# Two-layer trunk: spatial gating, gated convolution, latent attention, output projections

A Trainium2 kernel in Tile, and a series of changes to it. Each change is traced through the code, then its result is given.

For each of two layers the kernel keeps the activations as split high and low `F32R` parts in 128-partition tiles and multiplies weight blocks by them with three matmuls per product. Most projections go through `pair`, which computes two blocks at once with a seven-product scheme over sums and differences of quadrants, in PSUM banks `bx`, `bw` and `by`. After each product `pair` calls `step`, which advances generator tasks such as `task_b`, `task_a` and `task_kr`, so their vector, scalar and transpose work is written between the matmuls. Results are spilled to DRAM tiles and fetched again by later stages. Tiles share slots by tag, the framework derives waits from reads and writes of the same tile, and a tile of a full tag waits until an earlier one is released.

## The inputs

The reference program's inputs, by name, type and shape:

~~~text
x: float32 [1, 512, 2048]
p: float32 [2, 1, 512, 256]
positions: int32 [1, 512]
attn_norm: float32 [2, 2048]
w_in: float32 [2, 2048, 6720]
sgu_norm: float32 [2, 4, 128]
w_spatial: float32 [2, 4, 128, 128]
b_spatial: float32 [2, 4, 128]
conv_w: float32 [2, 3, 512]
conv_b: float32 [2, 512]
kv_norm: float32 [2, 512]
w_ukv: float32 [2, 512, 2048]
q_nope_norm: float32 [2, 128]
q_rope_norm: float32 [2, 64]
k_nope_norm: float32 [2, 128]
k_rope_norm: float32 [2, 64]
out_norm: float32 [2, 2048]
w_out: float32 [2, 2048, 2048]
ple_norm: float32 [2, 2048]
w_ple_gate: float32 [2, 2048, 2048]
w_ple_proj: float32 [2, 256, 2048]
~~~

## The kernel

This version passes the check below. Parts that the changes do not touch are left out, as marked.

~~~python
import math
from contextlib import ExitStack
import numpy as np
import concourse.bass as bass
import concourse.tile as tile
from concourse import mybir
from concourse.masks import make_identity
from concourse._compat import with_exitstack
F32 = mybir.dt.float32
F32R = mybir.dt.float32r
I32 = mybir.dt.int32
AF = mybir.ActivationFunctionType
ALU = mybir.AluOpType
AX = mybir.AxisListType
P = 128
S = 512
NT = S // P
D = 2048
KD = D // P
DEPTH = 2
HEADS = 8
NPAIR = HEADS // 2
NOPE, ROPE, VD = 128, 64, 128
HALF = ROPE // 2
RANK = 512
KR = RANK // P
KP = 2
EPS = 1e-6
SCALE = (NOPE + ROPE) ** -0.5
OFF_U, OFF_V, OFF_ZA = 0, 512, 1024
OFF_B, OFF_C, OFF_H, OFF_ZB = 1536, 2048, 2560, 3072
OFF_Q = 3584
OFF_KV = OFF_Q + HEADS * (NOPE + ROPE)
OFF_KR = OFF_KV + RANK
OFF_ZC = OFF_KR + ROPE
G512 = [OFF_ZA, OFF_U, OFF_ZB, OFF_C, OFF_H, OFF_B, OFF_ZC, OFF_ZC + 512]
I_ZA, I_U, I_ZB, I_C, I_H, I_B, I_ZC0, I_ZC1 = range(8)
FQ = 2 * (NOPE + ROPE)
FK = FQ + HALF
C_ATTN, C_PLE, C_OUT, C_KVN, C_QN, C_KN, C_CW, C_CB, C_BS = 0, 16, 32, 48, 52, 53, 54, 66, 70
NCOL = 74
R_SGU, R_QR, R_KR = 0, 512, 576
NROW = 640
INV_FREQ = [
# ... lines 45 to 53 left out
TURNS = {2.0 ** 16: 0.37835047045272496, 2.0 ** 2: 0.6366197723675814}
NU = 60
ST, FN = (2, 2, 2, 1, 1), (1, 1, 0, 1, 0)
def _chunks(value, bits, n):
    out, rest = [], value
    for i in range(1, n + 1):
        step = 2.0 ** (-bits * i)
        c = math.floor(rest / step) * step
        out.append(c)
        rest -= c
    return out, rest
@with_exitstack
def trunk(ctx, tc, xT, pT, pos, freq, pars, rows, wsp, wckv, wv, w512, wq0, wq, wkv, wout, wgate, wple, outT):
    nc = tc.nc
    v, a, g, pe, sync = nc.vector, nc.scalar, nc.gpsimd, nc.tensor, nc.sync
    cst = ctx.enter_context(tc.tile_pool(name="cst", bufs=1))
    lay = ctx.enter_context(tc.tile_pool(name="lay", bufs=1))
    sml = ctx.enter_context(tc.tile_pool(name="sml", bufs=4))
    wst = ctx.enter_context(tc.tile_pool(name="wst", bufs=3))
    tmp = ctx.enter_context(tc.tile_pool(name="tmp", bufs=2))
    big = ctx.enter_context(tc.tile_pool(name="big", bufs=NU))
    psp = ctx.enter_context(tc.tile_pool(name="psp", bufs=8, space=bass.MemoryType.PSUM))
    drp = ctx.enter_context(tc.tile_pool(name="drp", bufs=1, space=bass.MemoryType.DRAM))
    cnt = [0]
    def nm(s):
        cnt[0] += 1
        return f"{s}{cnt[0]}"
    def U(s, dt=F32):
        return big.tile([P, S], dt, tag="u", name=nm(s))
    def T(s, tag, dt=F32):
        return tmp.tile([P, S], dt, tag=tag, name=nm(s), bufs=2)
    BANKS = {"mm": 2, "s": 3, "o": 1, "tr": 2}
    def bank(tag="tr"):
        return psp.tile([P, S], F32, tag=tag, name=nm(tag), bufs=BANKS[tag])
    def small(n, s="sm"):
        return sml.tile([P, n], F32, tag=f"{s}{n}", name=nm(s))
    W2, HS = 2 * S, S // 2
    ident = cst.tile([P, P], F32, name="ident")
    make_identity(nc, ident)
    ones = cst.tile([P, P], F32, name="ones")
    g.memset(ones, 1.0)
    mhalf = cst.tile([P, 32], F32, name="mhalf")
    g.memset(mhalf, -0.5)
    par = cst.tile([P, DEPTH * NCOL], F32, name="par")
    sync.dma_start(par, pars)
    warm = cst.tile([P, 1], F32, name="warm")
    a.activation(out=warm, in_=ones[:, 0:1], func=AF.Square)
    hdram = drp.tile([KD, P, S], F32, name="hdram")
    ydram = drp.tile([8, P, S], F32, name="ydram")
    mdram = drp.tile([KD, P, S], F32, name="mdram")
    def split(src, gain=None, hi=None, lo=None):
        if gain is None:
            a.copy(hi, src)
            v.tensor_tensor(out=lo, in0=src, in1=hi.bitcast(F32), op=ALU.subtract)
        else:
            a.activation(out=hi, in_=src, func=AF.Copy, scale=gain)
            v.scalar_tensor_tensor(out=lo, in0=src, scalar=gain, in1=hi.bitcast(F32),
                                   op0=ALU.mult, op1=ALU.subtract)
    def splitU(src, gain=None):
        hi, lo = U("hi", F32R), U("lo", F32R)
        split(src, gain, hi, lo)
        return hi, lo
    def wtile(s, tag, dt=F32):
        return wst.tile([P, W2], dt, tag=tag, name=nm(s), bufs={"R": 4, "raw": 4, "whi": 3, "wlo": 3}[tag])
    def parts(raw, n, tags=("whi", "wlo")):
        hi, lo = wtile("whi", tags[0], F32R), wtile("wlo", tags[1], F32R)
        split(raw[:, :n], None, hi[:, :n], lo[:, :n])
        return hi, lo
    def weight(load, n=2 * S, tags=("whi", "wlo")):
        raw = wtile("raw", "raw")
        load(raw)
        return parts(raw, n, tags)
    def kview(w, i, n, ft):
        return w.rearrange("p (f i c) -> p f i c", f=4, i=2)[:, :, i, :] if ft else w[:, i * n:(i + 1) * n]
    def like(ps, ft):
        return ps.rearrange("p (f c) -> p f c", f=4) if ft else ps
    def mm3(out, lh, ll, rh, rl, start, stop, **kw):
        pe.matmul(out, lh, rh, start=start, stop=False, **kw)
        pe.matmul(out, lh, rl, start=False, stop=False, **kw)
        pe.matmul(out, ll, rh, start=False, stop=stop, **kw)
    def ftload(w, u):
        return lambda raw: sync.dma_start(raw.rearrange("p (q c) -> p q c", q=2),
                                          w[2 * u:2 * u + 2].rearrange("q p c -> p q c"))
    class Stat:
        def __init__(self):
            self.acc = None
        def add(self, src):
            if self.acc is None:
                self.acc = tmp.tile([P, S], F32, tag="acc", name=nm("acc"), bufs=1)
                a.activation(out=self.acc, in_=src, func=AF.Square)
            else:
                sq = T("sq", "e2")
                a.activation(out=sq, in_=src, func=AF.Square)
                v.tensor_tensor(out=self.acc, in0=self.acc, in1=sq, op=ALU.add)
        def mean(self, n, eps=EPS):
            ps = bank()
            for t in range(NT):
                pe.matmul(ps[:, t:t + 1], self.acc[:, t * P:(t + 1) * P], ones[:, 0:1], start=True, stop=True)
            m = small(NT, "mean")
            v.tensor_scalar(out=m, in0=ps[:, 0:NT], scalar1=1.0 / n, scalar2=eps, op0=ALU.mult, op1=ALU.add)
            return m
    def rpow(m, n, out=None):
        r = small(n, "rs") if out is None else out
        g.tensor_tensor(out=r, in0=m, in1=mhalf[:, 0:n], op=ALU.pow)
        return r
    def rroot(m, n, count):
        g.tensor_scalar(out=m, in0=m, scalar1=1.0 / count, scalar2=EPS, op0=ALU.mult, op1=ALU.add)
        return rpow(m, n)
    def tokrow(r):
        d = T("diag", "e1")
        v.tensor_tensor(out=blocks(d), in0=ident.unsqueeze(1).to_broadcast([P, NT, P]),
                        in1=r.unsqueeze(2).to_broadcast([P, NT, P]), op=ALU.mult)
        ps = bank()
        pe.matmul(ps, ones, d, start=True, stop=True)
        rt = lay.tile([P, S], F32, tag="rT", name=nm("rT"), bufs=2)
        a.copy(rt, ps)
        return rt
    def blocks(t, n=4):
        return t.rearrange("p (b c) -> p b c", b=n)
    def scaled(x, r, n):
        x3 = blocks(x, n)
        v.tensor_tensor(out=x3, in0=x3, in1=r.unsqueeze(2).to_broadcast(list(x3.shape)), op=ALU.mult)
    def tables(res):
        W = NT * HALF
        pi = cst.tile([P, NT], I32, name="pi")
        g.dma_start(pi, pos)
        fr = cst.tile([P, HALF], F32, name="fr")
# ... lines 181 to 183 left out
        def w(s):
            return tmp.tile([P, W], F32, tag="rp", name=nm(s), bufs=4)
        def rnd(src, unit, s):
            m = 1.5 * 2.0 ** 23 * unit
            r = w(s)
            v.tensor_scalar(out=r, in0=src, scalar1=m, scalar2=None, op0=ALU.add)
            v.tensor_scalar(out=r, in0=r, scalar1=m, scalar2=None, op0=ALU.subtract)
            return r
# ... lines 192 to 197 left out
        for unit, bits, n in ((2.0 ** 16, 9, 4), (2.0 ** 2, 11, 2)):
# ... lines 199 to 204 left out
            for c in cs + [rest]:
# ... lines 206 to 209 left out
                if first:
                    v.tensor_tensor(out=turn, in0=q, in1=r, op=ALU.subtract)
                    first = False
                else:
                    v.tensor_tensor(out=q, in0=q, in1=r, op=ALU.subtract)
                    v.tensor_tensor(out=turn, in0=turn, in1=q, op=ALU.add)
# ... lines 216 to 228 left out
        sin = cst.tile([P, W], F32, name="sin")
        a.activation(out=sin, in_=turn, func=AF.Sin)
        ab = w("ab")
        a.activation(out=ab, in_=turn, func=AF.Abs)
        v.tensor_scalar(out=ab, in0=ab, scalar1=-1.0, scalar2=math.pi / 2.0, op0=ALU.mult, op1=ALU.add)
        cos = cst.tile([P, W], F32, name="cos")
        a.activation(out=cos, in_=ab, func=AF.Sin)
        res.extend((cos, sin))
    def rope_gains(row, cos, sin, scale, s):
        out = []
        for t, half in ((cos, 0), (sin, 1), (cos, 1), (sin, 0)):
            if isinstance(s, str):
                o = lay.tile([P, NT, HALF], F32, tag=f"{s}{len(out)}", name=nm(s))
            else:
                o = blocks(s[:, len(out) * P:(len(out) + 1) * P])
            gb = row[:, half * HALF:(half + 1) * HALF].unsqueeze(1).to_broadcast([P, NT, HALF])
            v.tensor_tensor(out=o, in0=t.rearrange("p (t c) -> p t c", t=NT), in1=gb, op=ALU.mult)
            if scale != 1.0:
                v.tensor_scalar(out=o, in0=o, scalar1=scale, scalar2=None, op0=ALU.mult)
            out.append(o)
        return out
    def rope(x, tabs, nh, outs):
        c1, s2, c2, s1 = tabs
        def b(t):
            return t.unsqueeze(2).to_broadcast([P, NT, nh, HALF])
        x1, x2 = x[:, :, :, 0:HALF], x[:, :, :, HALF:ROPE]
        for lo, (xa, ta, xb, tb, op) in ((0, (x1, c1, x2, s2, ALU.subtract)), (HALF, (x2, c2, x1, s1, ALU.add))):
            m1 = tmp.tile([P, NT, nh, HALF], F32, tag="rp", name=nm("rp"), bufs=4)
            m2 = tmp.tile([P, NT, nh, HALF], F32, tag="rp", name=nm("rp"), bufs=4)
            v.tensor_tensor(out=m1, in0=xa, in1=b(ta), op=ALU.mult)
            v.tensor_tensor(out=m2, in0=xb, in1=b(tb), op=ALU.mult)
            for h in range(nh):
                v.tensor_tensor(out=outs[h][:, :, :, lo:lo + HALF],
                                in0=m1[:, :, h].unsqueeze(2).to_broadcast([P, NT, 2, HALF]),
                                in1=m2[:, :, h].unsqueeze(2).to_broadcast([P, NT, 2, HALF]), op=op)
    def transpose4(src):
        ps = bank()
        for t in range(NT):
            pe.transpose(ps[:, t * P:(t + 1) * P], src(t), ident)
        return ps
    col = lambda i, c: par[:, i * NCOL + c:i * NCOL + c + 1]
    class Operand:
        def __init__(self):
            self.x11, self.x21, self.x2, self.sa, self.sb = {}, {}, {}, {}, {}
        def put(self, k, src, gain):
            if k < KD // 2:
                for d, o in ((self.x11, 0), (self.x21, HS)):
                    t = U("xp", F32R)
                    split(src[:, o:o + HS], gain, t[:, 0:HS], t[:, HS:S])
                    d[k] = t
            else:
                self.x2[k - KD // 2] = splitU(src, gain)
        def plain(self, k, t):
            if k < KD // 2:
                x, o = (self.x11[k], t * P) if t < 2 else (self.x21[k], (t - 2) * P)
                return x[:, o:o + P], x[:, HS + o:HS + o + P]
            h, l = self.x2[k - KD // 2]
            return h[:, t * P:(t + 1) * P], l[:, t * P:(t + 1) * P]
        def combine(self, j, src, L):
            xa, xb = T("xa", "e1"), T("xb", "e5")
            for x, k in ((xa, j), (xb, j + KD // 2)):
                g.dma_start(x, src[k])
                a.activation(out=x, in_=x, func=AF.Copy, scale=col(L, C_ATTN + k))
            lo, up = slice(0, HS), slice(HS, S)
            v.tensor_tensor(out=xb[:, up], in0=xb[:, up], in1=xa[:, up], op=ALU.subtract)
            v.tensor_tensor(out=xa[:, up], in0=xa[:, lo], in1=xa[:, up], op=ALU.subtract)
            v.scalar_tensor_tensor(out=xa[:, lo], in0=xb[:, up], scalar=-1.0, in1=xa[:, lo],
                                   op0=ALU.mult, op1=ALU.subtract)
            v.scalar_tensor_tensor(out=xb[:, lo], in0=xa[:, lo], scalar=-1.0, in1=xb[:, lo],
                                   op0=ALU.mult, op1=ALU.subtract)
            self.sa[j], self.sb[j] = splitU(xa), splitU(xb)
        def get(self, name, k, t):
            o = t * P
            if name == "A11":
                x = self.x11[k]
                return x[:, o:o + P], x[:, HS + o:HS + o + P]
            d, off = {"A12": (self.x2, 0), "A22": (self.x2, HS), "S2": (self.sa, 0), "S3": (self.sa, HS),
                      "S4": (self.sb, 0), "S1": (self.sb, HS)}[name]
            h, l = d[k]
            return h[:, off + o:off + o + P], l[:, off + o:off + o + P]
    st = Stat()
    X = Operand()
    def load0(k):
        t = T("x", "e7")
        a.dma_start(t, xT[k])
        X.put(k, t, col(0, C_ATTN + k))
        st.add(t)
    trig = []
    for L in range(DEPTH):
        C = lambda c: col(L, c)
        row = lay.tile([P, NROW - R_QR], F32, tag="row", name=nm("row"))
        g.dma_start(row, rows[L, R_QR:].partition_broadcast(P))
        src = xT if L == 0 else hdram
        def ft(gi):
            def load(kk, raw):
                o = slice(kk % 2 * HS, (kk % 2 + 1) * HS)
                sync.dma_start(raw.rearrange("p (f c) -> p f c", f=4),
                               w512[L, gi, :, kk // 2, :, o].rearrange("f p c -> p f c"))
            return load, True
        def rowsof(*pieces):
            n = sum(p[2] for p in pieces)
            def load(kk, raw):
                d = raw[:, :2 * n].rearrange("p (i c) -> p i c", i=2)
                at = 0
                for w, o, c in pieces:
                    sync.dma_start(d[:, :, at:at + c], w[2 * kk:2 * kk + 2, :, o:o + c].rearrange("i p c -> p i c"))
                    at += c
            return load, False
        def spill(s):
            return drp.tile([NT, P, S], F32, name=nm(s))
        def fetch(dst, sp, c):
            g.dma_start(dst.rearrange("p (t c) -> p t c", t=NT), sp[:, :, c].rearrange("t p c -> p t c"))
        pb = {("c", t): bank(tg) for t, tg in zip(range(NT), ("mm", "mm", "tr", "tr"))}
        pb.update({("h", t): bank(tg) for t, tg in zip(range(NT), ("s", "s", "s", "o"))})
        blk = {"c": I_C, "h": I_H}
        def first(b):
            raw = wtile("raw", "raw")
            hi, lo = wtile("whi", "whi", F32R), wtile("wlo", "wlo", F32R)
            for i in range(2):
                sync.dma_start(kview(raw, i, S, True),
                               w512[L, blk[b], :, 0, :, i * P:(i + 1) * P].rearrange("f p c -> p f c"))
                split(*(kview(x, i, S, True) for x in (raw,)), None, kview(hi, i, S, True), kview(lo, i, S, True))
            return hi, lo
        for kk in range(KD // 2):
            if L == 0:
                load0(2 * kk)
                load0(2 * kk + 1)
            w = {b: first(b) if L == 0 and kk == 0 else weight(lambda raw: ft(blk[b])[0](kk, raw)) for b in "ch"}
            order = [(b, i) for i in range(2) for b in "ch"]
            for b, i in order if kk + 1 < KD // 2 else sorted(order):
                wh, wl = w[b]
                k = 2 * kk + i
                for t in range(NT):
                    xh, xl = X.plain(k, t)
                    mm3(like(pb[b, t], True), xh, xl, kview(wh, i, S, True), kview(wl, i, S, True),
                        k == 0, k == KD - 1)
            if 2 <= kk:
                X.combine(kk - 2, src, L)
        cs = []
        for t in range(NT):
            c = U("c")
            a.copy(c, pb["c", t])
            cs.append(c)
        rN = lay.tile([P, NT], F32, tag="rN", name=nm("rN"))
        rpow(st.mean(D), NT, rN)
        rM = lay.tile([P, NT], F32, tag="rM", name=nm("rM"))
        v.tensor_scalar(out=rM, in0=rN, scalar1=-1.0, scalar2=None, op0=ALU.mult)
        r2 = small(NT, "r2")
        v.tensor_tensor(out=r2, in0=rN, in1=rN, op=ALU.mult)
        chd = spill("chd")
        for t in range(NT):
            v.scalar_tensor_tensor(out=cs[t], in0=pb["h", t], scalar=r2[:, t:t + 1], in1=cs[t],
                                   op0=ALU.mult, op1=ALU.mult)
            g.dma_start(chd[t], cs[t])
        SLOTS = [("mm", "mm"), ("s", "s"), ("s", "o")]
        turn = [0]
        def pair(b0, b1, n, out, step):
            (ld0, ftl), (ld1, _) = b0, b1
            tx, tw, ty = (SLOTS[(turn[0] + i) % 3] for i in range(3))
            turn[0] += 1
            n2, KK = 2 * n, KD // 4
            def product(bk, name, w, kk, first=False):
                wh, wl = w
                for i in range(2):
                    for t in range(2):
                        ah, al = X.get(name, 2 * kk + i, t)
                        mm3(like(bk[t][:, :n], ftl), ah, al, kview(wh, i, n, ftl), kview(wl, i, n, ftl),
                            first and kk + i == 0, kk == KK - 1 and i == 1, skip_group_check=True)
                step()
            def pr(raw):
                return parts(raw, n2)
            def load(ld, kk, tag="raw"):
                raw = wtile("raw", tag)
                ld(kk, raw)
                return raw
            def add(x, y):
                v.tensor_tensor(out=x[:, :n2], in0=x[:, :n2], in1=y[:, :n2], op=ALU.add)
            def copied(bk, tag, r, o):
                cp = [T("ev", tag)[:, :n] for _ in range(2)]
                for t in range(2):
                    a.activation(out=cp[t], in_=bk[t][:, :n], func=AF.Copy, scale=r[:, o + t:o + t + 1])
                return cp
            def plus(cp, bk, r, o):
                for t in range(2):
                    v.scalar_tensor_tensor(out=cp[t], in0=bk[t][:, :n], scalar=r[:, o + t:o + t + 1], in1=cp[t],
                                           op0=ALU.mult, op1=ALU.add)
            bx = [bank(t) for t in tx]
            R = []
            bw = None
            for kk in range(KK):
                R.append(load(ld0, kk, "R"))
                raw = load(ld1, kk)
                product(bx, "A11", pr(R[kk]), kk, True)
                add(R[kk], raw)
                if kk == 1:
                    bw = [bank(t) for t in tw]
                if kk:
                    product(bw, "S1", pr(R[kk - 1]), kk - 1, True)
            c1 = copied(bx, "e1", rN, 0)
            product(bw, "S1", pr(R[KK - 1]), KK - 1, True)
            c5 = copied(bw, "e5", rM, 2)
            by = [bank(t) for t in ty]
            for kk in range(KK):
                raw = load(ld1, kk + KK)
                ra = load(ld1, kk)
                product(bw, "S4", pr(raw), kk)
                add(R[kk], raw)
                add(ra, raw)
                product(by, "S3", pr(ra), kk, True)
                if kk:
                    product(bx, "S2", pr(R[kk - 1]), kk - 1)
            c7 = copied(by, "e7", rN, 2)
            product(bx, "S2", pr(R[KK - 1]), KK - 1)
            for t in range(2):
                v.tensor_tensor(out=c5[t], in0=c5[t], in1=c7[t], op=ALU.subtract)
            c2 = copied(bx, "e2", rM, 0)
            plus(c5, bx, rM, 2)
            plus(c2, bw, rM, 0)
            for t in range(2):
                out(1, t, c2[t])
            for t in range(2):
                out(1, 2 + t, c5[t])
            by = [bank(t) for t in ty]
            for kk in range(KK):
                raw = load(ld0, kk + KK)
                product(by, "A12", pr(raw), kk, True)
                add(R[kk], raw)
                if kk:
                    product(bx, "A22", pr(R[kk - 1]), kk - 1)
            plus(c1, by, rN, 0)
            for t in range(2):
                out(0, t, c1[t])
            product(bx, "A22", pr(R[KK - 1]), KK - 1)
            plus(c7, bx, rN, 2)
            for t in range(2):
                out(0, 2 + t, c7[t])
        tasks = []
        def step(n=1):
            while tasks and n:
                try:
                    next(tasks[0])
                    n -= 1
                except StopIteration:
                    tasks.pop(0)
        def to(*sps):
            def out(j, t, x):
                sp, n = sps[j]
                g.dma_start(sp[t][:, :n], x[:, :n])
            return out
        def combos(ks):
            for k in ks:
                X.combine(k, src, L)
                yield
        bd, zbd, ud, zad, vd, ckd = (spill(s) for s in ("bd", "zbd", "ud", "zad", "vd", "ckd"))
        qd = [spill("qd") for _ in range(NPAIR)]
        zcd = [spill("zcd") for _ in range(2)]
        rows_ab = {}
        def task_b():
            st_b = Stat()
            cols = [slice(f * P, (f + 1) * P) for f in range(4)]
            def get(s, sp, f):
                x = U(s)
                fetch(x, sp, cols[f])
                return x
            x, z = get("ch", chd, 0), get("zb", zbd, 0)
            yield
            yield
            yield
            for f in range(4):
                w = lambda j: C(C_CW + 4 * j + f)
                ps = transpose4(lambda t: x[:, t * P:(t + 1) * P])
                y = U("yb")
                a.activation(out=y, in_=ps, func=AF.Identity, scale=w(1), bias=C(C_CB + f))
                b = get("b", bd, f)
                yield
                v.scalar_tensor_tensor(out=y[:, 1:S], in0=ps[:, 0:S - 1], scalar=w(0), in1=y[:, 1:S],
                                       op0=ALU.mult, op1=ALU.add)
                a.activation(out=z, in_=z, func=AF.Silu)
                yield
                v.scalar_tensor_tensor(out=y[:, 0:S - 1], in0=ps[:, 1:S], scalar=w(2), in1=y[:, 0:S - 1],
                                       op0=ALU.mult, op1=ALU.add)
                yield
                v.tensor_tensor(out=b, in0=b, in1=z, op=ALU.mult)
                if f < 3:
                    x = get("ch", chd, f + 1)
                yield
                ps = transpose4(lambda t: b[:, t * P:(t + 1) * P])
                v.tensor_tensor(out=y, in0=y, in1=ps, op=ALU.mult)
                g.dma_start(ydram[4 + f], y)
                if f < 3:
                    z = get("zb", zbd, f + 1)
                yield
                st_b.add(y)
                yield
            rows_ab[4] = tokrow(rpow(st_b.mean(512), NT))
        def task_a():
            ss = small(2 * NT, "ssa")
            for half in range(2):
                for hp in range(2):
                    c = slice(hp * HS, (hp + 1) * HS)
                    def get(s, sp):
                        x = U(s)
                        g.dma_start(x.rearrange("p (t c) -> p t c", t=2),
                                    sp[2 * half:2 * half + 2, :, c].rearrange("t p c -> p t c"))
                        return x
                    y, z, vl = get("u", ud), get("za", zad), get("vn", vd)
                    yield
                    yield
                    yield
                    a.activation(out=z, in_=z, func=AF.Silu)
                    yield
                    v.tensor_tensor(out=y, in0=y, in1=z, op=ALU.mult)
                    vh = U("vh", F32R)
                    a.copy(vh, vl)
                    yield
                    v.tensor_tensor(out=vl.bitcast(F32R), in0=vl, in1=vh.bitcast(F32), op=ALU.subtract)
                    wsh, wsl = weight(lambda raw: sync.dma_start(raw[:, 0:HS], wsp[L][:, c]), HS)
                    four = lambda x: x.rearrange("p (t h c) -> p t h c", t=2, h=2)
                    yield
                    ps = bank()
                    for h in range(2):
                        m = slice(h * P, (h + 1) * P)
                        mm3(ps[:, h * HS:(h + 1) * HS].rearrange("p (t c) -> p t c", t=2), wsh[:, m], wsl[:, m],
                            four(vh)[:, :, h, :], four(vl.bitcast(F32R))[:, :, h, :], True, True)
                    for h in range(2):
                        yh = four(y)[:, :, h, :]
                        v.scalar_tensor_tensor(out=yh, in0=ps[:, h * HS:(h + 1) * HS].rearrange("p (t c) -> p t c", t=2),
                                               scalar=C(C_BS + 2 * hp + h), in1=yh, op0=ALU.add, op1=ALU.mult)
                    yield
                    for t in range(2):
                        i = (2 * half + t) * 2 + hp
                        a.activation(out=ps[:, t * HS:(t + 1) * HS], in_=y[:, t * HS:(t + 1) * HS], func=AF.Square,
                                     accum_out=ss[:, i:i + 1])
                    yield
                    ps = bank()
                    for h in range(2):
                        for t in range(2):
                            o = (2 * h + t) * P
                            pe.transpose(ps[:, o:o + P], four(y)[:, t, h, :], ident)
                    x = U("ya")
                    a.copy(x, ps)
                    g.dma_start(ydram[2 * hp:2 * hp + 2, :, half * HS:(half + 1) * HS].rearrange("h p s -> p h s"),
                                x.rearrange("p (h s) -> p h s", h=2))
                    yield
            m = small(NT, "mean")
            s2 = ss.rearrange("p (t h) -> p t h", h=2)
            v.tensor_tensor(out=m, in0=s2[:, :, 0], in1=s2[:, :, 1], op=ALU.add)
            rows_ab[0] = tokrow(rroot(m, NT, 512))
        sgu = []
        ssk = lay.tile([P, NT], F32, tag="ssk", name=nm("ssk"))
        def out_v(j, t, x):
            if j == 1:
                sq = U("sq")
                a.activation(out=sq, in_=x, func=AF.Square, accum_out=ssk[:, t:t + 1])
                g.dma_start(ckd[t], x)
                return
            sq = T("sq", "e5")
            a.activation(out=sq, in_=x, func=AF.Square)
            m = small(4, "ms")
            v.tensor_reduce(out=m, in_=blocks(sq), axis=AX.X, op=ALU.add)
            r = rroot(m, 4, P)
            if not sgu:
                sgu.append(U("sgu"))
                g.dma_start(sgu[0], rows[L, R_SGU:R_SGU + 512].partition_broadcast(P))
            v.tensor_tensor(out=x, in0=x, in1=sgu[0], op=ALU.mult)
            scaled(x, r, 4)
            g.dma_start(vd[t], x)
        ck = []
        keys = []
        qtab, ktab = [], []
        def task_kr():
            xk, sq = U("xk")[:, 0:NT * ROPE], U("sq")
            for i in range(2):
                g.dma_start(blocks(xk)[:, :, i * HALF:(i + 1) * HALF], qd[i][:, :, FQ:FK].rearrange("t p c -> p t c"))
            qtab.extend(rope_gains(row[:, 0:ROPE], *trig, SCALE, "qt"))
            yield
            kt = U("kt")
            ktab.extend(rope_gains(row[:, R_KR - R_QR:], *trig, 1.0, kt))
            yield
            yield
            a.activation(out=sq[:, 0:NT * ROPE], in_=xk, func=AF.Square)
            m = small(4, "ms")
            v.tensor_reduce(out=m, in_=blocks(sq[:, 0:NT * ROPE]), axis=AX.X, op=ALU.add)
            r = rroot(m, NT, ROPE)
            yield
            scaled(xk, r, NT)
            d = sq.rearrange("p (t d c) -> p t d c", t=NT, d=2)
            rope(xk.rearrange("p (t h c) -> p t h c", t=NT, h=1), ktab, 1, [d])
            yield
            ps = transpose4(lambda t: d[:, t].rearrange("p d c -> p (d c)"))
            krh, krl = U("krh", F32R), U("krl", F32R)
            a.copy(krh, ps)
            v.tensor_tensor(out=krl[0:ROPE], in0=ps[0:ROPE], in1=krh[0:ROPE].bitcast(F32), op=ALU.subtract)
            g.memset(krl[ROPE:P].bitcast(F32), 0.0)
            keys.extend((krh, krl))
        def task_ck():
            skv = lay.tile([P, NT], F32, tag="skv", name=nm("skv"))
            g.tensor_scalar(out=ssk, in0=ssk, scalar1=1.0 / RANK, scalar2=EPS, op0=ALU.mult, op1=ALU.add)
            rpow(ssk, NT, skv)
            keys.append(skv)
            for f in range(KR):
                x = T("ck", "e7")
                fetch(x, ckd, slice(f * P, (f + 1) * P))
                for _ in range(8 if f == 0 else 2):
                    yield
                ps = transpose4(lambda t: x[:, t * P:(t + 1) * P])
                ck.append(splitU(ps, C(C_KVN + f)))
        ys = [None] * KD
        def task_y():
            order = (4, 5, 6, 7, 0, 1, 2, 3)
            got = {}
            def get(i):
                if i < len(order):
                    got[i] = U("y")
                    g.dma_start(got[i], ydram[order[i]])
# ... lines 644 to 653 left out
        def drain():
            while tasks:
                step()
# ... lines 657 to 661 left out
        if L == 0:
            tasks.append(tables(trig))
        pair(rowsof((wv[L], 0, 512)), rowsof((wckv[L], 0, 512)), 512, out_v, step)
        drain()
        tasks.extend((task_a(), task_kr()))
        pair(rowsof((wq0[L], 0, FK)), rowsof((wq[L, 0], 0, FQ), (wq0[L], FK, HALF)), FK,
             to((qd[0], FK), (qd[1], FK)), step)
        pair(rowsof((wq[L, 1], 0, FQ)), rowsof((wq[L, 2], 0, FQ)), FQ, to((qd[2], FQ), (qd[3], FQ)), step)
        drain()
        def out_z(j, t, x):
            a.activation(out=x, in_=x, func=AF.Silu)
            g.dma_start(zcd[j][t], x)
        done = [0]
        def step6():
            done[0] += 1
            step(1 if done[0] <= 16 else 2)
        tasks.extend((task_ck(), task_y()))
        pair(ft(I_ZC0), ft(I_ZC1), 512, out_z, step6)
        drain()
        krh, krl, skv = keys
        qgain = small(1, "qg")
        v.tensor_scalar(out=qgain, in0=C(C_QN), scalar1=SCALE, scalar2=None, op0=ALU.mult)
        qr, qs = [None], {}
        raw, side, sz = {}, {}, {}
        def rms_parts(ps, scale, w):
            sq = T("sq", "e5")
            a.activation(out=sq[:, :w], in_=ps, func=AF.Square, scale=scale)
            m = small(1, "ms")
            v.tensor_reduce(out=m, in_=sq[:, :w], axis=AX.X, op=ALU.add)
            v.tensor_scalar(out=m, in0=m, scalar1=1.0 / w, scalar2=EPS, op0=ALU.mult, op1=ALU.add)
            r = rpow(m, 1)
            v.tensor_scalar(out=r, in0=r, scalar1=scale, scalar2=None, op0=ALU.mult)
            return r
        def kv(h):
            kn = U("kn")
            kvh, kvl = U("kvh", F32R), U("kvl", F32R)
            n = NOPE + VD
            wh, wl = weight(lambda r: sync.dma_start(r.rearrange("p (k c) -> p k c", k=2),
                                                     wkv[L, h].rearrange("k p c -> p k c")), tags=("R", "R"))
            for b in range(2):
                pb = bank("mm")
                for t in (2 * b, 2 * b + 1):
                    o = slice(t * P, (t + 1) * P)
                    ps = pb[:, t % 2 * n:(t % 2 + 1) * n]
                    for k in range(KR):
                        c = slice(k * n, (k + 1) * n)
                        mm3(ps, ck[k][0][:, o], ck[k][1][:, o], wh[:, c], wl[:, c], k == 0, k == KR - 1)
                for t in (2 * b, 2 * b + 1):
# ... lines 710 to 716 left out
        def kside(h):
            kn, kvh, kvl = raw.pop(h)
            ps = transpose4(lambda t: kn[:, t * P:(t + 1) * P])
            side[h] = [splitU(ps, C(C_KN)), kvh, kvl]
        def qload(h):
            p, o = h // 2, h % 2
            q, sq = U("qn"), U("sq")
            fetch(q, qd[p], slice(o * P, (o + 1) * P))
            a.activation(out=sq, in_=q, func=AF.Square)
            m = small(4, "ms")
            v.tensor_reduce(out=m, in_=blocks(sq), axis=AX.X, op=ALU.add)
            scaled(q, rroot(m, NT, P), NT)
            if o == 0:
                x = U("qr")
                fetch(x, qd[p], slice(2 * P, 3 * P))
                a.activation(out=sq, in_=x, func=AF.Square)
                m = small(8, "ms")
                v.tensor_reduce(out=m, in_=blocks(sq, 8), axis=AX.X, op=ALU.add)
                scaled(x, rroot(m, 8, ROPE), 8)
                qr[0] = x
            d = sq.rearrange("p (t d c) -> p t d c", t=NT, d=2)
# ... lines 738 to 778 left out
        def weightsT(pn):
            out = []
            for jj in range(2):
                ps = bank()
                for j in range(2):
                    c = slice((2 * jj + j) * P, (2 * jj + j + 1) * P)
                    for i in range(2):
                        pe.transpose(ps[:, j * HS + i * P:j * HS + (i + 1) * P], pn[i][:, c], ident)
                out.append(splitU(ps))
            return out
# ... lines 789 to 803 left out
        def wout_part(f, half, ps, q, w):
            wh, wl = w
            for i in range(4):
                c = slice((4 * q + i) * P, (4 * q + i + 1) * P)
                k = 8 * half + 4 * q + i
                mm3(ps, wh[:, c], wl[:, c], ys[k][0], ys[k][1], k % 8 == 0, k % 8 == 7)
        def fillers():
            for f in range(KD):
                ps = bank("mm")
                w = weight(ftload(wout[L, f], 0))
                for q in range(2):
                    wout_part(f, 0, ps, q, w)
                    if q == 1:
                        t = T("old", "e7")
                        g.dma_start(t, src[f])
                        v.tensor_tensor(out=t, in0=ps, in1=t, op=ALU.add)
                        sync.dma_start(mdram[f], t)
                    yield
        fl = fillers()
        def F(n=1):
            for _ in range(n):
                next(fl, None)
# ... lines 826 to 881 left out
        TAGS = ("mm", "s", "mm", "s", "s", "o")
        rC = [None]
        def ev_out(k, ps):
            t = T("mid", "e7")
            g.dma_start(t, mdram[k])
            if rC[0] is None:
                rC[0] = tokrow(rpow(st_c.mean(2 * 512), NT))
            hn = U("h")
            v.tensor_tensor(out=hn, in0=ps, in1=rC[0], op=ALU.mult)
            v.tensor_tensor(out=hn, in0=hn, in1=t, op=ALU.add)
            hs.append(hn)
            xs.append(splitU(hn, C(C_PLE + k)))
            st_p.add(hn)
        def groups(part, evac):
            for fs in [(0, 1, 2)] + [(f,) for f in range(3, KD)]:
                pss = {f: bank(TAGS[f % len(TAGS)]) for f in fs}
                ws = {}
                for u in range(2):
                    for f in fs:
                        part(f, u, pss[f], ws)
                        if u:
                            evac(f, pss[f])
        def out_part(f, u, ps, ws):
            if u == 0:
                ws[f] = weight(ftload(wout[L, f], 1))
            wout_part(f, 1, ps, u, ws[f])
# ... lines 908 to 910 left out
        X = Operand()
# ... lines 912 to 934 left out
        def gate_part(f, u, ps, ws):
            wh, wl = weight(ftload(wgate[L, f], u))
            for i in range(8):
                c = slice(i * P, (i + 1) * P)
                k = 8 * u + i
                mm3(ps, wh[:, c], wl[:, c], xs[k][0], xs[k][1], k == 0, k == KD - 1)
        groups(gate_part, ev_gate)
def _ftiles(w):
    k, n = w.shape
    return np.ascontiguousarray(w.reshape(k // 512, 4, P, n // P, P).transpose(3, 0, 2, 1, 4)).reshape(n // P, k // 512, P, 512)
def _layout(x, p, positions, attn_norm, w_in, sgu_norm, w_spatial, b_spatial, conv_w, conv_b,
            kv_norm, w_ukv, q_nope_norm, q_rope_norm, k_nope_norm, k_rope_norm,
            out_norm, w_out, ple_norm, w_ple_gate, w_ple_proj):
    A = {}
# ... lines 949 to 963 left out
    def pair(i, q):
        o = OFF_Q + 2 * q * hq
        w = w_in[i]
        parts = [w[:, o:o + NOPE], w[:, o + hq:o + hq + NOPE], w[:, o + NOPE:o + hq], w[:, o + hq + NOPE:o + 2 * hq]]
        if q == 0:
            parts.append(w[:, OFF_KR:OFF_KR + ROPE])
        return np.concatenate(parts, 1).reshape(KD, P, -1)
# ... lines 971 to 979 left out
def kernel(**inputs):
# ... lines 981 to 985 left out
    for name, t in arrays.items():
        t = np.ascontiguousarray(t)
        feed[f"in_{name}_dram"] = t
        args.append(nc.dram_tensor(f"in_{name}_dram", t.shape, mybir.dt.from_np(t.dtype), kind="ExternalInput").ap())
    args.append(nc.dram_tensor("out_0_dram", (KD, P, S), F32, kind="ExternalOutput").ap())
# ... lines 991 to 995 left out
~~~

## The check

Each version is built for the chip and then run in the instruction-level simulator with its race detector on. The run must end, and the outputs must be finite and agree with the reference within bounds. A version can fail by a data race (a PSUM bank conflict among them), a semaphore race, a deadlock, NaN or inf, wrong values, a read of memory that it has not written, or a refusal by the build. The simulator fills memory that was never written with NaN and refuses most reads of bytes that still belong to an earlier tile. Tile gives a tile its slot at its first write; tiles of one tag take their slots in the order in which the code first writes them, while other ready work may be reordered; a deadlock over slots is found when the kernel is built.

## Change 1, to the kernel above

~~~diff
--- before.py
+++ after.py
@@ -114,15 +114,16 @@
         split(src, gain, hi, lo)
         return hi, lo
     def wtile(s, tag, dt=F32):
-        return wst.tile([P, W2], dt, tag=tag, name=nm(s), bufs={"R": 4, "raw": 4, "whi": 3, "wlo": 3}[tag])
-    def parts(raw, n, tags=("whi", "wlo")):
-        hi, lo = wtile("whi", tags[0], F32R), wtile("wlo", tags[1], F32R)
+        return wst.tile([P, W2], dt, tag=tag, name=nm(s), bufs={"R": 4, "raw": 6, "whi": 3}[tag])
+    def parts(raw, n, keep=False, tag="whi"):
+        hi = wtile("whi", tag, F32R)
+        lo = wtile("wlo", "raw", F32R) if keep else raw.bitcast(F32R)
         split(raw[:, :n], None, hi[:, :n], lo[:, :n])
         return hi, lo
-    def weight(load, n=2 * S, tags=("whi", "wlo")):
+    def weight(load, n=2 * S, tag="whi"):
         raw = wtile("raw", "raw")
         load(raw)
-        return parts(raw, n, tags)
+        return parts(raw, n, False, tag)
     def kview(w, i, n, ft):
         return w.rearrange("p (f i c) -> p f i c", f=4, i=2)[:, :, i, :] if ft else w[:, i * n:(i + 1) * n]
     def like(ps, ft):
@@ -237,10 +238,7 @@
     def rope_gains(row, cos, sin, scale, s):
         out = []
         for t, half in ((cos, 0), (sin, 1), (cos, 1), (sin, 0)):
-            if isinstance(s, str):
-                o = lay.tile([P, NT, HALF], F32, tag=f"{s}{len(out)}", name=nm(s))
-            else:
-                o = blocks(s[:, len(out) * P:(len(out) + 1) * P])
+            o = lay.tile([P, NT, HALF], F32, tag=f"{s}{len(out)}", name=nm(s))
             gb = row[:, half * HALF:(half + 1) * HALF].unsqueeze(1).to_broadcast([P, NT, HALF])
             v.tensor_tensor(out=o, in0=t.rearrange("p (t c) -> p t c", t=NT), in1=gb, op=ALU.mult)
             if scale != 1.0:
@@ -316,8 +314,8 @@
     trig = []
     for L in range(DEPTH):
         C = lambda c: col(L, c)
-        row = lay.tile([P, NROW - R_QR], F32, tag="row", name=nm("row"))
-        g.dma_start(row, rows[L, R_QR:].partition_broadcast(P))
+        row = lay.tile([P, NROW], F32, tag="row", name=nm("row"))
+        g.dma_start(row, rows[L].partition_broadcast(P))
         src = xT if L == 0 else hdram
         def ft(gi):
             def load(kk, raw):
@@ -343,7 +341,7 @@
         blk = {"c": I_C, "h": I_H}
         def first(b):
             raw = wtile("raw", "raw")
-            hi, lo = wtile("whi", "whi", F32R), wtile("wlo", "wlo", F32R)
+            hi, lo = wtile("whi", "whi", F32R), raw.bitcast(F32R)
             for i in range(2):
                 sync.dma_start(kview(raw, i, S, True),
                                w512[L, blk[b], :, 0, :, i * P:(i + 1) * P].rearrange("f p c -> p f c"))
@@ -395,8 +393,8 @@
                         mm3(like(bk[t][:, :n], ftl), ah, al, kview(wh, i, n, ftl), kview(wl, i, n, ftl),
                             first and kk + i == 0, kk == KK - 1 and i == 1, skip_group_check=True)
                 step()
-            def pr(raw):
-                return parts(raw, n2)
+            def pr(raw, keep=True):
+                return parts(raw, n2, keep)
             def load(ld, kk, tag="raw"):
                 raw = wtile("raw", tag)
                 ld(kk, raw)
@@ -434,7 +432,7 @@
                 product(bw, "S4", pr(raw), kk)
                 add(R[kk], raw)
                 add(ra, raw)
-                product(by, "S3", pr(ra), kk, True)
+                product(by, "S3", pr(ra, False), kk, True)
                 if kk:
                     product(bx, "S2", pr(R[kk - 1]), kk - 1)
             c7 = copied(by, "e7", rN, 2)
@@ -582,28 +580,24 @@
                 a.activation(out=sq, in_=x, func=AF.Square, accum_out=ssk[:, t:t + 1])
                 g.dma_start(ckd[t], x)
                 return
-            sq = T("sq", "e5")
+            sq = U("sq")
             a.activation(out=sq, in_=x, func=AF.Square)
             m = small(4, "ms")
             v.tensor_reduce(out=m, in_=blocks(sq), axis=AX.X, op=ALU.add)
             r = rroot(m, 4, P)
-            if not sgu:
-                sgu.append(U("sgu"))
-                g.dma_start(sgu[0], rows[L, R_SGU:R_SGU + 512].partition_broadcast(P))
-            v.tensor_tensor(out=x, in0=x, in1=sgu[0], op=ALU.mult)
+            v.tensor_tensor(out=x, in0=x, in1=row[:, R_SGU:R_SGU + 512], op=ALU.mult)
             scaled(x, r, 4)
             g.dma_start(vd[t], x)
         ck = []
         keys = []
         qtab, ktab = [], []
         def task_kr():
-            xk, sq = U("xk")[:, 0:NT * ROPE], U("sq")
+            xk, sq = T("xk", "e7")[:, 0:NT * ROPE], T("sq", "e7")
             for i in range(2):
                 g.dma_start(blocks(xk)[:, :, i * HALF:(i + 1) * HALF], qd[i][:, :, FQ:FK].rearrange("t p c -> p t c"))
-            qtab.extend(rope_gains(row[:, 0:ROPE], *trig, SCALE, "qt"))
+            qtab.extend(rope_gains(row[:, R_QR:R_QR + ROPE], *trig, SCALE, "qt"))
             yield
-            kt = U("kt")
-            ktab.extend(rope_gains(row[:, R_KR - R_QR:], *trig, 1.0, kt))
+            ktab.extend(rope_gains(row[:, R_KR:R_KR + ROPE], *trig, 1.0, "kt"))
             yield
             yield
             a.activation(out=sq[:, 0:NT * ROPE], in_=xk, func=AF.Square)
@@ -697,7 +691,7 @@
             kvh, kvl = U("kvh", F32R), U("kvl", F32R)
             n = NOPE + VD
             wh, wl = weight(lambda r: sync.dma_start(r.rearrange("p (k c) -> p k c", k=2),
-                                                     wkv[L, h].rearrange("k p c -> p k c")), tags=("R", "R"))
+                                                     wkv[L, h].rearrange("k p c -> p k c")), tag="R")
             for b in range(2):
                 pb = bank("mm")
                 for t in (2 * b, 2 * b + 1):
~~~

The change drops the `wlo` buffers, writes some low parts over `raw`, widens `row`, and moves scratch tiles of `out_v` and `task_kr` to other tags. Two things are to be checked: whether every `raw` whose low part is written in place has no later reader of its original value, and whether the `e7` tiles of `task_kr` get and release their slots in order with `c7` in `pair`.

`weight` and `first` own their `raw`, and nothing reads its original value after `split`. `ra` is split with `keep` false after `add(ra, raw)`, its last other use. `R`, the `S4` raw and the `A12` raw keep their values. In `split` the copy to `hi` precedes the overwrite, so this place holds.

`pair` calls `step` 28 times and `task_a` yields 36 times. Its 37th advance, the ninth step of the `wq[L, 1]` pair, reaches `tokrow` and then starts `task_kr`. `c1 = copied(bx, "e1", rN, 0)` already fills both `e1` slots, so `diag` waits, and `tokrow`'s `tr` bank with it. `task_kr` writes `xk` and `sq` in `e7`; its `transpose4` bank stands behind `tokrow`'s in `tr`, so `sq` stays. `c7[0]` takes the slot of `xk`; `c7[1]` waits for `sq`.

Without `c7[1]`, the first `by[1]` is not freed and `c5[1]` cannot release `bx[1]`. `A12` of 0 and 1 and `A22` of 0 hold all three `whi` slots, so `A12` of 2 never splits. Neither `c1` tile finishes, and `diag` waits forever.

Verdict: it deadlocks.

Result: the version deadlocked.

~~~text
DeadlockException: Deadlock detected!
Tile qt2483_12995 (needed by I-12996, InstTensorTensor from kernel.py::243) is waiting for a slot of tag 'qt0' of pool 'lay' (bufs=1); all of that tag's slots are held by qt686_3699.
Tile qt2484_12998 (needed by I-12999, InstTensorTensor from kernel.py::243) is waiting for a slot of tag 'qt1' of pool 'lay' (bufs=1); all of that tag's slots are held by qt687_3702.
Tile qt2485_13001 (needed by I-13002, InstTensorTensor from kernel.py::243) is waiting for a slot of tag 'qt2' of pool 'lay' (bufs=1); all of that tag's slots are held by qt688_3705.
Tile qt2486_13004 (needed by I-13005, InstTensorTensor from kernel.py::243) is waiting for a slot of tag 'qt3' of pool 'lay' (bufs=1); all of that tag's slots are held by qt689_3708.
[cut]
~~~

## Change 2, to the kernel above

~~~diff
--- before.py
+++ after.py
@@ -582,7 +582,7 @@
                 a.activation(out=sq, in_=x, func=AF.Square, accum_out=ssk[:, t:t + 1])
                 g.dma_start(ckd[t], x)
                 return
-            sq = T("sq", "e5")
+            sq = U("sq")
             a.activation(out=sq, in_=x, func=AF.Square)
             m = small(4, "ms")
             v.tensor_reduce(out=m, in_=blocks(sq), axis=AX.X, op=ALU.add)
~~~

The change takes the scratch tile `sq` for the `j == 0` branch of `out_v` from the `U` pool instead of the `e5` tag. Two things are to be checked: whether the `u` slots left beside the operand tiles of `X` and `sgu` suffice for `sq` at each call, and whether `sq` is fully written by the `Square` activation before `tensor_reduce` reads it.

`X` owns 8 tiles in `x11`, 8 in `x21`, and 16 each in `x2`, `sa` and `sb`. `x21` is read only by `plain`, in the first loop, and `get` never names it. That leaves 56 operand tiles during `pair`, out of `NU = 60`. `sgu` makes 57 and `sq` 58. `sq` is touched by `a.activation(out=sq, in_=x, func=AF.Square)` and `v.tensor_reduce`, which need only `x` and the small `m`. Its slot therefore comes back without waiting on any later `u` tile, and the four `j == 0` calls can follow one another through it. The four `j == 1` tiles are written earlier in code order and end with their single activation.

This pair has `n` equal to 512, so `x` is the full width of its `ev` tile, and `sq` is `[P, S]` with `S` equal to 512. The activation writes all 512 columns. `blocks(sq)` reads four blocks of 128, the same 512 columns, and the dependency through `sq` makes the vector engine wait for the scalar engine.

Verdict: it passes the check.

Result: the version passed the check.

## Change 3, to the kernel above

~~~diff
--- before.py
+++ after.py
@@ -510,15 +510,17 @@
                 yield
                 v.tensor_tensor(out=b, in0=b, in1=z, op=ALU.mult)
                 if f < 3:
-                    x = get("ch", chd, f + 1)
+                    z = get("zb", zbd, f + 1)
+                yield
                 yield
                 ps = transpose4(lambda t: b[:, t * P:(t + 1) * P])
                 v.tensor_tensor(out=y, in0=y, in1=ps, op=ALU.mult)
                 g.dma_start(ydram[4 + f], y)
                 if f < 3:
-                    z = get("zb", zbd, f + 1)
+                    b = get("b", bd, f + 1)
                 yield
                 st_b.add(y)
+                yield
                 yield
             rows_ab[4] = tokrow(rpow(st_b.mean(512), NT))
         def task_a():
~~~

The change rearranges the prefetches in `task_b`, putting the `z` fetch where the `x` fetch stood and a `b` fetch where the `z` fetch stood, and adds two yields per block. Two things are to be checked: whether `x`, `z` and `b` all hold block `f` when pass `f` uses them, and whether the `u` slots that the fetches take are released in time for later `U` tiles.

Before the loop, `x, z = get("ch", chd, 0), get("zb", zbd, 0)` fetches block 0 of both. `z` is reassigned by `z = get("zb", zbd, f + 1)` after `b` has been multiplied by it, so each pass finds its own block. `b` is fetched again at the top by `b = get("b", bd, f)`, so it is right too, and the new fetch of `b` is merely unread. For `x` no assignment remains inside the loop. In passes 1, 2 and 3, `ps = transpose4(lambda t: x[:, t * P:(t + 1) * P])` still transposes columns 0 to 127 of `chd`, while `w(0)`, `w(1)`, `w(2)` and the bias come from column `f`.

The slots do not stop the run. The live tiles within a pass are `x`, `z`, `y` and `b`, four as in the kernel it starts from, and the unread `b` gives its slot back after its transfer.

So `ydram[5]`, `ydram[6]` and `ydram[7]` receive block 0 convolved with other blocks' taps. 384 of the 512 features of this branch, and the norm that `st_b` collects, are wrong.

Verdict: it gives wrong values.

Result: the version gave wrong values.

~~~text
output 0 (1, 512, 2048): relative error 9.722e-01 (under 2e-2 is asked for); farthest at (0, 264, 281): -9.603662490844727 for 31.636619567871094
~~~

## Change 4, on top of change 2

~~~diff
--- before.py
+++ after.py
@@ -114,15 +114,16 @@
         split(src, gain, hi, lo)
         return hi, lo
     def wtile(s, tag, dt=F32):
-        return wst.tile([P, W2], dt, tag=tag, name=nm(s), bufs={"R": 4, "raw": 4, "whi": 3, "wlo": 3}[tag])
-    def parts(raw, n, tags=("whi", "wlo")):
-        hi, lo = wtile("whi", tags[0], F32R), wtile("wlo", tags[1], F32R)
+        return wst.tile([P, W2], dt, tag=tag, name=nm(s), bufs={"R": 4, "raw": 6, "whi": 3}[tag])
+    def parts(raw, n, keep=False, tag="whi"):
+        hi = wtile("whi", tag, F32R)
+        lo = wtile("wlo", "raw", F32R) if keep else raw.bitcast(F32R)
         split(raw[:, :n], None, hi[:, :n], lo[:, :n])
         return hi, lo
-    def weight(load, n=2 * S, tags=("whi", "wlo")):
+    def weight(load, n=2 * S, tag="whi"):
         raw = wtile("raw", "raw")
         load(raw)
-        return parts(raw, n, tags)
+        return parts(raw, n, False, tag)
     def kview(w, i, n, ft):
         return w.rearrange("p (f i c) -> p f i c", f=4, i=2)[:, :, i, :] if ft else w[:, i * n:(i + 1) * n]
     def like(ps, ft):
@@ -237,10 +238,7 @@
     def rope_gains(row, cos, sin, scale, s):
         out = []
         for t, half in ((cos, 0), (sin, 1), (cos, 1), (sin, 0)):
-            if isinstance(s, str):
-                o = lay.tile([P, NT, HALF], F32, tag=f"{s}{len(out)}", name=nm(s))
-            else:
-                o = blocks(s[:, len(out) * P:(len(out) + 1) * P])
+            o = lay.tile([P, NT, HALF], F32, tag=f"{s}{len(out)}", name=nm(s))
             gb = row[:, half * HALF:(half + 1) * HALF].unsqueeze(1).to_broadcast([P, NT, HALF])
             v.tensor_tensor(out=o, in0=t.rearrange("p (t c) -> p t c", t=NT), in1=gb, op=ALU.mult)
             if scale != 1.0:
@@ -316,8 +314,8 @@
     trig = []
     for L in range(DEPTH):
         C = lambda c: col(L, c)
-        row = lay.tile([P, NROW - R_QR], F32, tag="row", name=nm("row"))
-        g.dma_start(row, rows[L, R_QR:].partition_broadcast(P))
+        row = lay.tile([P, NROW], F32, tag="row", name=nm("row"))
+        g.dma_start(row, rows[L].partition_broadcast(P))
         src = xT if L == 0 else hdram
         def ft(gi):
             def load(kk, raw):
@@ -343,7 +341,7 @@
         blk = {"c": I_C, "h": I_H}
         def first(b):
             raw = wtile("raw", "raw")
-            hi, lo = wtile("whi", "whi", F32R), wtile("wlo", "wlo", F32R)
+            hi, lo = wtile("whi", "whi", F32R), raw.bitcast(F32R)
             for i in range(2):
                 sync.dma_start(kview(raw, i, S, True),
                                w512[L, blk[b], :, 0, :, i * P:(i + 1) * P].rearrange("f p c -> p f c"))
@@ -395,8 +393,8 @@
                         mm3(like(bk[t][:, :n], ftl), ah, al, kview(wh, i, n, ftl), kview(wl, i, n, ftl),
                             first and kk + i == 0, kk == KK - 1 and i == 1, skip_group_check=True)
                 step()
-            def pr(raw):
-                return parts(raw, n2)
+            def pr(raw, keep=True):
+                return parts(raw, n2, keep)
             def load(ld, kk, tag="raw"):
                 raw = wtile("raw", tag)
                 ld(kk, raw)
@@ -434,7 +432,7 @@
                 product(bw, "S4", pr(raw), kk)
                 add(R[kk], raw)
                 add(ra, raw)
-                product(by, "S3", pr(ra), kk, True)
+                product(by, "S3", pr(ra, False), kk, True)
                 if kk:
                     product(bx, "S2", pr(R[kk - 1]), kk - 1)
             c7 = copied(by, "e7", rN, 2)
@@ -451,8 +449,8 @@
             by = [bank(t) for t in ty]
             for kk in range(KK):
                 raw = load(ld0, kk + KK)
-                product(by, "A12", pr(raw), kk, True)
                 add(R[kk], raw)
+                product(by, "A12", pr(raw, False), kk, True)
                 if kk:
                     product(bx, "A22", pr(R[kk - 1]), kk - 1)
             plus(c1, by, rN, 0)
@@ -574,7 +572,6 @@
             s2 = ss.rearrange("p (t h) -> p t h", h=2)
             v.tensor_tensor(out=m, in0=s2[:, :, 0], in1=s2[:, :, 1], op=ALU.add)
             rows_ab[0] = tokrow(rroot(m, NT, 512))
-        sgu = []
         ssk = lay.tile([P, NT], F32, tag="ssk", name=nm("ssk"))
         def out_v(j, t, x):
             if j == 1:
@@ -587,23 +584,19 @@
             m = small(4, "ms")
             v.tensor_reduce(out=m, in_=blocks(sq), axis=AX.X, op=ALU.add)
             r = rroot(m, 4, P)
-            if not sgu:
-                sgu.append(U("sgu"))
-                g.dma_start(sgu[0], rows[L, R_SGU:R_SGU + 512].partition_broadcast(P))
-            v.tensor_tensor(out=x, in0=x, in1=sgu[0], op=ALU.mult)
+            v.tensor_tensor(out=x, in0=x, in1=row[:, R_SGU:R_SGU + 512], op=ALU.mult)
             scaled(x, r, 4)
             g.dma_start(vd[t], x)
         ck = []
         keys = []
         qtab, ktab = [], []
         def task_kr():
-            xk, sq = U("xk")[:, 0:NT * ROPE], U("sq")
+            xk, sq = T("xk", "e7")[:, 0:NT * ROPE], T("sq", "e7")
             for i in range(2):
                 g.dma_start(blocks(xk)[:, :, i * HALF:(i + 1) * HALF], qd[i][:, :, FQ:FK].rearrange("t p c -> p t c"))
-            qtab.extend(rope_gains(row[:, 0:ROPE], *trig, SCALE, "qt"))
+            qtab.extend(rope_gains(row[:, R_QR:R_QR + ROPE], *trig, SCALE, "qt"))
             yield
-            kt = U("kt")
-            ktab.extend(rope_gains(row[:, R_KR - R_QR:], *trig, 1.0, kt))
+            ktab.extend(rope_gains(row[:, R_KR:R_KR + ROPE], *trig, 1.0, "kt"))
             yield
             yield
             a.activation(out=sq[:, 0:NT * ROPE], in_=xk, func=AF.Square)
@@ -697,7 +690,7 @@
             kvh, kvl = U("kvh", F32R), U("kvl", F32R)
             n = NOPE + VD
             wh, wl = weight(lambda r: sync.dma_start(r.rearrange("p (k c) -> p k c", k=2),
-                                                     wkv[L, h].rearrange("k p c -> p k c")), tags=("R", "R"))
+                                                     wkv[L, h].rearrange("k p c -> p k c")), tag="R")
             for b in range(2):
                 pb = bank("mm")
                 for t in (2 * b, 2 * b + 1):
~~~

The change removes the `wlo` buffers, writes most low parts over `raw`, moves the `A12` split behind `add`, widens `row`, and moves `task_kr` scratch to `e7`. Two things are to be checked: whether every tile split without `keep` has had all reads of its original value before the overwrite, and whether the `e7` slots taken by `xk` and `sq` are free of `c7` when needed.

Tiles split without `keep` are the `raw` of `weight` and `first`, whose original values nobody reads again, `ra` after `add(ra, raw)`, and the `A12` raw. The last is now read by `add(R[kk], raw)` before `pr(raw, False)` overwrites it. Every original value is consumed in time.

`task_a` yields nine times in each of four passes. With 28 steps per `pair`, its tail runs at the ninth step of the `wq[L, 1]` pair, where both `e1` slots belong to `c1`. `tokrow`'s `diag` therefore waits, so its `tr` bank is not written, and `task_kr`'s later `transpose4` bank must queue behind it. That transpose is the last reader of `sq`, which keeps one of the two `e7` slots. `xk` is released after `rope`; `c7[0]` takes its slot and `c7[1]` finds none.

`by[1]` then stays occupied, and `bx[1]` still awaits `plus(c5, bx, rM, 2)`, which needs `c7[1]`. `A12` 0, `A12` 1 and `A22` 0 keep the three `whi` slots, so `A12` 2 cannot start. `c1` is never completed, its `e1` slots never come free, and the circle closes.

Verdict: it deadlocks.

Result: the version deadlocked.

~~~text
DeadlockException: Deadlock detected!
Tile qt2443_12955 (needed by I-12956, InstTensorTensor from kernel.py::243) is waiting for a slot of tag 'qt0' of pool 'lay' (bufs=1); all of that tag's slots are held by qt670_3683.
Tile qt2444_12958 (needed by I-12959, InstTensorTensor from kernel.py::243) is waiting for a slot of tag 'qt1' of pool 'lay' (bufs=1); all of that tag's slots are held by qt671_3686.
Tile qt2445_12961 (needed by I-12962, InstTensorTensor from kernel.py::243) is waiting for a slot of tag 'qt2' of pool 'lay' (bufs=1); all of that tag's slots are held by qt672_3689.
Tile qt2446_12964 (needed by I-12965, InstTensorTensor from kernel.py::243) is waiting for a slot of tag 'qt3' of pool 'lay' (bufs=1); all of that tag's slots are held by qt673_3692.
[cut]
~~~
